# Expert loop of the MoE layer: ordering of the accumulator, the per-expert scalars and the trip boundary moved onto `s_acc` and a new `s_cur`

A Trainium2 kernel in raw Bass, reviewed for correctness before it was run.

## The reference

~~~python
import math, functools
import jax, jax.numpy as jnp
from jax import lax
import numpy as np
D_MODEL = 1024
BATCH = 1
SEQ = 128
DEPTH = 2
DEC_BATCH = 1
DEC_SEQ = 256
PAST_LEN = 128
GRID_W = 64
HEAD_DIM = 64
D_ATT = D_MODEL // 2
D_CMLP = D_MODEL // 4
D_CONV = D_MODEL - D_ATT - D_CMLP
D_MIX = D_ATT + D_CMLP + D_CONV
H_ATT = D_ATT // HEAD_DIM
H_CMLP = D_CMLP // HEAD_DIM
CHUNK = 128
CONV_W = 3
NA_KH = 8
NA_KW = 16
NA_QB = 16
NA_KB = 32
D_IN = 3 * D_ATT + 2 * D_CMLP + 3 * D_CONV
D_FF = 2816
N_EXPERTS = 8
TOP_K = 2
N_MOD = 6
EPS = 1e-6
NEG_INF = -1e30
N_DENSE = (DEPTH + 1) // 2
N_MOE = DEPTH // 2
kernel_name = "hybrid_natten_gmlp_shortconv_dit_step"
def rms_norm(x, g):
    xf = x.astype(jnp.float32)
    y = xf * lax.rsqrt(jnp.mean(xf * xf, axis=-1, keepdims=True) + EPS)
    return (y * g.astype(jnp.float32)).astype(x.dtype)
def ada_modulation(cvec, w, b):
    mod = jax.nn.silu(cvec) @ w + b
    return mod.reshape(cvec.shape[0], N_MOD, 1, D_MODEL)
def split_projection(p):
    sizes = [D_ATT] * 3 + [D_CMLP] * 2 + [D_CONV] * 3
    offs = [int(o) for o in np.cumsum(sizes)[:-1]]
    return jnp.split(p, offs, axis=-1)
def context_attention(q, k, v):
    s = jnp.einsum('bqhd,bkhd->bhqk', q, k).astype(jnp.float32) * (HEAD_DIM ** -0.5)
    p = jax.nn.softmax(s, axis=-1).astype(v.dtype)
    return jnp.einsum('bhqk,bkhd->bqhd', p, v)
def neighbourhood_attention(q, k, v, k_ctx, v_ctx, rpb):
    bsz, n, nh, dh = q.shape
    rows = n // GRID_W
    kh = min(NA_KH, rows)
    ncb = GRID_W // NA_QB
    r = jnp.arange(rows)
    row_start = jnp.clip(r - kh // 2, 0, rows - kh)
    row_idx = row_start[:, None] + jnp.arange(kh)
    qcol = jnp.arange(ncb)[:, None] * NA_QB + jnp.arange(NA_QB)
    kb0 = jnp.clip(jnp.arange(ncb) * NA_QB - NA_KW // 2, 0, GRID_W - NA_KB)
    col_idx = kb0[:, None] + jnp.arange(NA_KB)
    col_start = jnp.clip(qcol - NA_KW // 2, 0, GRID_W - NA_KW)
    kcol = col_idx[:, None, :]
    valid = (kcol >= col_start[:, :, None]) & (kcol < col_start[:, :, None] + NA_KW)
    kg = k.reshape(bsz, rows, GRID_W, nh, dh)
    vg = v.reshape(bsz, rows, GRID_W, nh, dh)
    ri = row_idx[:, :, None, None]
    ci = col_idx[None, None, :, :]
    kl = kg[:, ri, ci]
    vl = vg[:, ri, ci]
    qb = q.reshape(bsz, rows, ncb, NA_QB, nh, dh)
    scale = HEAD_DIM ** -0.5
    s_loc = jnp.einsum('brnqhd,brinkhd->bhrnqik', qb, kl).astype(jnp.float32) * scale
    dr_i = (row_idx - r[:, None]) + (NA_KH - 1)
    dc_i = jnp.clip(kcol - qcol[:, :, None] + (NA_KW - 1), 0, 2 * NA_KW - 2)
    bias = rpb[:, dr_i[:, None, None, :, None], dc_i[None, :, :, None, :]]
    s_loc = s_loc + bias[None].astype(jnp.float32)
    s_loc = jnp.where(valid[None, None, None, :, :, None, :], s_loc, NEG_INF)
    s_ctx = jnp.einsum('brnqhd,bkhd->bhrnqk', qb, k_ctx).astype(jnp.float32) * scale
    n_loc = kh * NA_KB
    s = jnp.concatenate([s_loc.reshape(bsz, nh, rows, ncb, NA_QB, n_loc), s_ctx], axis=-1)
    p = jax.nn.softmax(s, axis=-1).astype(v.dtype)
    p_loc = p[..., :n_loc].reshape(bsz, nh, rows, ncb, NA_QB, kh, NA_KB)
    p_ctx = p[..., n_loc:]
    o = (jnp.einsum('bhrnqik,brinkhd->brnqhd', p_loc, vl)
         + jnp.einsum('bhrnqk,bkhd->brnqhd', p_ctx, v_ctx))
    return o.reshape(bsz, n, nh, dh)
def chunk_gating_mlp(u, vm, g_v, w_s, b_s):
    bsz, n, _ = u.shape
    u = jax.nn.gelu(u)
    vm = rms_norm(jax.nn.gelu(vm), g_v)
    vc = vm.reshape(bsz, n // CHUNK, CHUNK, H_CMLP, HEAD_DIM)
    mixed = jnp.einsum('hpq,bcqhd->bcphd', w_s, vc) + b_s.T[None, None, :, :, None]
    return u * mixed.reshape(bsz, n, D_CMLP)
def short_gated_conv(bg, cg, hx, w_conv):
    z = cg * hx
    n = z.shape[1]
    pad = CONV_W // 2
    zp = jnp.pad(z, ((0, 0), (pad, pad), (0, 0)))
    y = sum(zp[:, j:j + n] * w_conv[:, j] for j in range(CONV_W))
    return bg * y
def token_mixer(h, w_in, w_out, g_v, w_s, b_s, w_conv, attend):
    bsz, n, _ = h.shape
    q, k, v, u, vm, bg, cg, hx = split_projection(h @ w_in)
    q = q.reshape(bsz, n, H_ATT, HEAD_DIM)
    k = k.reshape(bsz, n, H_ATT, HEAD_DIM)
    v = v.reshape(bsz, n, H_ATT, HEAD_DIM)
    o_att = attend(q, k, v).reshape(bsz, n, D_ATT)
    o_mlp = chunk_gating_mlp(u, vm, g_v, w_s, b_s)
    o_conv = short_gated_conv(bg, cg, hx, w_conv)
    y = jnp.concatenate([o_att, o_mlp, o_conv], axis=-1) @ w_out
    return y, k, v
def swiglu(x, w_gu, w_d):
    g, u = jnp.split(x @ w_gu, 2, axis=-1)
    return (jax.nn.silu(g) * u) @ w_d
def moe_swiglu(x, w_router, w_gu, w_d):
    t = x.reshape(-1, D_MODEL)
    logits = (t @ w_router).astype(jnp.float32)
    top_v, top_i = lax.top_k(logits, TOP_K)
    gates = jax.nn.softmax(top_v, axis=-1)
    combine = jnp.sum(jax.nn.one_hot(top_i, N_EXPERTS, dtype=jnp.float32) * gates[..., None], axis=-2)
    combine = combine.astype(x.dtype)
    out = jnp.zeros_like(t)
    for e in range(N_EXPERTS):
        out = out + combine[:, e:e + 1] * swiglu(t, w_gu[e], w_d[e])
    return out.reshape(x.shape)
def setup_inputs(seed: int = 0) -> dict:
    key = jax.random.key(seed)
    ks = jax.random.split(key, 24)
    nrm = lambda k, shape, s: jax.random.normal(k, shape, jnp.float32) * s
    cache_shape = (DEC_BATCH, DEPTH, PAST_LEN, H_ATT, HEAD_DIM)
    return {
        'x_prompt': nrm(ks[0], (BATCH, SEQ, D_MODEL), 1.0),
        'x_sample': nrm(ks[1], (DEC_BATCH, DEC_SEQ, D_MODEL), 1.0),
        'cache_k': nrm(ks[2], cache_shape, 1.0),
        'cache_v': nrm(ks[3], cache_shape, 1.0),
        'c': nrm(ks[4], (DEC_BATCH, D_MODEL), 1.0),
        'c_ctx': nrm(ks[5], (D_MODEL,), 1.0),
        'w_ada': nrm(ks[6], (DEPTH, D_MODEL, N_MOD * D_MODEL), 0.5 * D_MODEL ** -0.5),
        'b_ada': nrm(ks[7], (DEPTH, N_MOD * D_MODEL), 0.01),
        'norm_g': 1.0 + nrm(ks[8], (DEPTH, 4, D_MODEL), 0.01),
        'w_in': nrm(ks[9], (DEPTH, D_MODEL, D_IN), D_MODEL ** -0.5),
        'w_out': nrm(ks[10], (DEPTH, D_MIX, D_MODEL), D_MIX ** -0.5),
        'rpb': nrm(ks[11], (DEPTH, H_ATT, 2 * NA_KH - 1, 2 * NA_KW - 1), 0.1),
        'g_v': 1.0 + nrm(ks[12], (DEPTH, D_CMLP), 0.01),
        'w_s': nrm(ks[13], (DEPTH, H_CMLP, CHUNK, CHUNK), CHUNK ** -0.5),
        'b_s': 1.0 + nrm(ks[14], (DEPTH, H_CMLP, CHUNK), 0.01),
        'w_conv': nrm(ks[15], (DEPTH, D_CONV, CONV_W), CONV_W ** -0.5),
        'w_ffn_gu': nrm(ks[16], (N_DENSE, D_MODEL, 2 * D_FF), D_MODEL ** -0.5),
        'w_ffn_d': nrm(ks[17], (N_DENSE, D_FF, D_MODEL), D_FF ** -0.5),
        'w_router': nrm(ks[18], (N_MOE, D_MODEL, N_EXPERTS), D_MODEL ** -0.5),
        'w_moe_gu': nrm(ks[19], (N_MOE, N_EXPERTS, D_MODEL, 2 * D_FF), D_MODEL ** -0.5),
        'w_moe_d': nrm(ks[20], (N_MOE, N_EXPERTS, D_FF, D_MODEL), D_FF ** -0.5),
    }
def reference(x_prompt, x_sample, cache_k, cache_v, c, c_ctx, w_ada, b_ada, norm_g,
              w_in, w_out, rpb, g_v, w_s, b_s, w_conv, w_ffn_gu, w_ffn_d,
              w_router, w_moe_gu, w_moe_d):
    def run_layer(x, cvec, l, attend):
        mod = ada_modulation(cvec, w_ada[l], b_ada[l])
        sh_m, sc_m, gt_m, sh_f, sc_f, gt_f = (mod[:, i] for i in range(N_MOD))
        h = rms_norm(x, norm_g[l, 0]) * (1 + sc_m) + sh_m
        y, k, v = token_mixer(h, w_in[l], w_out[l], g_v[l], w_s[l], b_s[l], w_conv[l], attend)
        x = x + gt_m * rms_norm(y, norm_g[l, 1])
        h = rms_norm(x, norm_g[l, 2]) * (1 + sc_f) + sh_f
        if l % 2 == 0:
            f = swiglu(h, w_ffn_gu[l // 2], w_ffn_d[l // 2])
        else:
            f = moe_swiglu(h, w_router[l // 2], w_moe_gu[l // 2], w_moe_d[l // 2])
        x = x + gt_f * rms_norm(f, norm_g[l, 3])
        return x, k, v
    cvec_ctx = c_ctx[None]
    xp = x_prompt
    ks_list, vs_list = [], []
    for l in range(DEPTH):
        xp, k, v = run_layer(xp, cvec_ctx, l, context_attention)
        ks_list.append(k)
        vs_list.append(v)
    new_cache_k = jnp.stack(ks_list, axis=1)
    new_cache_v = jnp.stack(vs_list, axis=1)
    xs = x_sample
    for l in range(DEPTH):
        attend = functools.partial(neighbourhood_attention, k_ctx=cache_k[:, l], v_ctx=cache_v[:, l], rpb=rpb[l])
        xs, _, _ = run_layer(xs, c, l, attend)
    return (xp, xs, new_cache_k, new_cache_v)
_drawn_inputs = setup_inputs
def setup_inputs(seed=0):
    import zlib
    import numpy as np
    out = dict(_drawn_inputs(seed))
    spreads = {}
    factors = {'rpb': 200.0,
     'g_v': 141.561,
     'b_s': 200.0,
     'cache_k': 8.0,
     'cache_v': 5.527,
     'norm_g': 2.875}
    for name, (base, spread) in spreads.items():
        noise = np.random.default_rng([zlib.crc32(name.encode()), seed]).standard_normal(out[name].shape)
        drawn = base * np.exp(spread * noise) if base else spread * noise
        out[name] = __import__('jax').numpy.asarray(drawn.astype(out[name].dtype))
    for name, factor in factors.items():
        out[name] = (out[name] * factor).astype(out[name].dtype)
    return out
~~~

## The kernel before

This version passed the check below.

Parts that the change does not touch are left out, as marked.

~~~python
from contextlib import ExitStack
import concourse.bass as bass
from concourse import mybir
F32 = mybir.dt.float32
F32R = mybir.dt.float32r
I32 = mybir.dt.int32
U32 = mybir.dt.uint32
ALU = mybir.AluOpType
ACT = mybir.ActivationFunctionType
AX_X = mybir.AxisListType.X
P = 128
NT = 3
D = 1024
KT = D // P
DEPTH = 2
HD = 64
NH = 8
D_ATT, D_CM, D_CV = 512, 256, 256
D_IN = 3 * D_ATT + 2 * D_CM + 3 * D_CV
OQ, OK, OV = 0, D_ATT, 2 * D_ATT
OU = 3 * D_ATT
OVM = OU + D_CM
OB = OVM + D_CM
OC = OB + D_CV
OH = OC + D_CV
D_FF = 2816
FK = D_FF // P
NE = 8
N_MOD = 6
EPS = 1e-6
NEG = -1e30
GW = 64
KH, KW = 8, 16
NDR = 6
ROWS = 4
SCALE = HD ** -0.5
CHUNK = 2048
RAW = 3
SPL = 3
ADA_B = N_MOD * D // 512
WIN_B = 6
N_ADA, N_WIN, N_WOUT = 2 * ADA_B, 11, 4
GU_B = D_FF // 256
N_GU, N_WD = 2 * GU_B, FK // 2
N_FFN = N_GU + N_WD
# ... lines 46 to 49 left out
EXP0 = WOUT0[1] + N_WOUT
assert EXP0 % RAW == 0 and N_FFN % RAW == 0
def mix_col(kt):
    return [OQ, OQ + 128, OQ + 256, OQ + 384, OU, OU + 128, OB, OB + 128][kt]
def build(nc, x_prompt, x_sample, cache_k, cache_v, c, c_ctx, w_ada, b_ada, norm_g, w_in, w_out, rpb,
          g_v, w_s, b_s, w_conv, w_ffn_gu, w_ffn_d, w_router, w_moe_gu, w_moe_d,
          y_prompt, y_sample, new_k, new_v, x_park, rpb_pad):
    with ExitStack() as ctx:
        ctx.enter_context(nc.allow_non_contiguous_dma(reason="a few small vectors go to columns"))
        def sb(name, shape, dt=F32):
            return ctx.enter_context(nc.sbuf_tensor(name, shape, dt))
        def sem(name):
            return ctx.enter_context(nc.semaphore(name))
# ... lines 63 to 89 left out
        def at(name, off, shape, dt=F32):
# ... lines 91 to 93 left out
            end[0] = max(end[0], arena + off + n)
            assert arena + off + n <= nc.sbuf_usable_end, (name, arena + off + n, nc.sbuf_usable_end)
            return nc.alloc_sbuf_tensor_at(name, shape, dt, offset=arena + off)
        hf = at("hf", 0, [P, KT, NT * P])
# ... lines 98 to 121 left out
        permT = at("permT", 24576, [P, NT, NT * P], F32R)
        wr = at("wr", 33792, [P, KT, NE])
        lg = at("lg", 34048, [P, NT, NE])
        m8 = at("m8", 34144, [P, NT, NE])
        ix = at("ix", 34240, [P, NT, NE], U32)
        ixf = at("ixf", 34336, [P, NT, NE])
        hot = at("hot", 34432, [P, NT, NE])
        ge = at("ge", 34528, [P, NT, 4])
        hot1 = at("hot1", 34624, [P, NT, NE])
        rt = at("rt", 75264, [P, 3, NT, NE])
        cnt = at("cnt", 75264 + 288, [P, NE])
        ntile = at("ntile", 75264 + 320, [P, NE], I32)
        cur = at("cur", 75264 + 352, [P, 3, NT])
        ones = at("ones", 75904, [P, P])
        before = at("before", 76416, [P, P])
        pad = at("pad", 60416, [P, 127])
        ps = ctx.enter_context(nc.psum_tensor("ps", [P, 8, 512], F32))
# ... lines 139 to 184 left out
        s_sc = sem("s_sc")
        s_sm = sem("s_sm")
        s_ex = sem("s_ex")
        s_pt = sem("s_pt")
        s_ptc = sem("s_ptc")
        s_pv = sem("s_pv")
        s_o = sem("s_o")
        s_mt = sem("s_mt")
        s_mhi = sem("s_mhi")
        s_mlo = sem("s_mlo")
        s_y = sem("s_y")
        s_yc = sem("s_yc")
        s_gt = sem("s_gt")
        s_xr = sem("s_xr")
        s_gu = sem("s_gu")
        s_sg = sem("s_sg")
        s_pm = sem("s_pm")
        s_ht = sem("s_ht")
        s_hhi = sem("s_hhi")
        s_hlo = sem("s_hlo")
        s_yf = sem("s_yf")
        s_park = sem("s_park")
        s_back = sem("s_back")
        s_wr = sem("s_wr")
        s_bt = sem("s_bt")
        s_btc = sem("s_btc")
        s_lg = sem("s_lg")
        s_rt = sem("s_rt")
        s_rte = sem("s_rte")
        s_hot = sem("s_hot")
        s_tri = sem("s_tri")
        s_pos = sem("s_pos")
        s_nt = sem("s_nt")
        s_perm = sem("s_perm")
        s_ga = sem("s_ga")
        s_ghi = sem("s_ghi")
        s_glo = sem("s_glo")
        s_yhi = sem("s_yhi")
        s_ylo = sem("s_ylo")
        s_pmt = sem("s_pmt")
        s_pmc = sem("s_pmc")
        s_scm = sem("s_scm")
        s_acc = sem("s_acc")
        s_out = sem("s_out")
        N_CONST = 10
        UNITS = [(0, h) for h in range(NH)] + [(t, h) for t in (1, 2) for h in range(NH)]
        NU = len(UNITS)
        def chunk_src(n):
            def rows(w, k):
                w = w.rearrange("(k p) n -> p k n", p=P)
                return [w[:, 0:k // 2, :], w[:, k // 2:k, :]], k
            for l in range(DEPTH):
                if ADA0[l] <= n < ADA0[l] + N_ADA:
                    b, h = divmod(n - ADA0[l], 2)
                    return rows(w_ada[l, 512 * h:512 * h + 512, 512 * b:512 * b + 512], 4)
                if WIN0[l] <= n < WIN0[l] + N_WIN:
                    b, h = divmod(n - WIN0[l], 2)
                    if b == 5:
                        return rows(w_in[l, :, 2560:2816], 8)
                    return rows(w_in[l, 512 * h:512 * h + 512, 512 * b:512 * b + 512], 4)
                if WOUT0[l] <= n < WOUT0[l] + N_WOUT:
                    q = n - WOUT0[l]
                    return rows(w_out[l, 256 * q:256 * q + 256, :], 2)
            return ffn_src(w_ffn_gu[0], w_ffn_d[0], n - FFN0)
        def ffn_src(gu, dn, j):
            if j < N_GU:
                b, h = divmod(j, 2)
                v = gu.rearrange("(k p) n -> p k n", p=P)
                return [v[:, 4 * h:4 * h + 4, o + 256 * b:o + 256 * b + 256] for o in (0, D_FF)], 0
            q = j - N_GU
            v = dn.rearrange("(k p) n -> p k n", p=P)
            return [v[:, 2 * q:2 * q + 1, :], v[:, 2 * q + 1:2 * q + 2, :]], 2
        def raw_parts(i, k):
            if k == 0:
                v = raw[i][:, :].rearrange("p (k n) -> p k n", k=4)
                return [v[:, :, 0:256], v[:, :, 256:512]]
            v = raw[i][:, :].rearrange("p (k n) -> p k n", k=k)
            return [v[:, 0:k // 2, :], v[:, k // 2:k, :]]
        class Chain:
            def __init__(self, eng, s):
                self.eng, self.s, self.n, self.base = eng, s, 0, 0
            def __call__(self, ins):
                self.n += 1
                ins.then_inc(self.s, 1)
                self.eng.wait_ge(self.s, self.base + self.n)
        block = ctx.enter_context(nc.Block())
        @block.sync
        def _(sp):
            def load(n):
                if n >= RAW:
                    sp.wait_ge(s_lo, n - RAW + 1)
                src, k = chunk_src(n)
                for to, of in zip(raw_parts(n % RAW, k), src):
                    sp.dma_start(to, of).then_inc(s_raw[n % RAW], 16)
            sp.dma_start(sil[:, :, 0], c_ctx.rearrange("(k p) -> p k", p=P)).then_inc(s_c, 16)
            sp.dma_start(sil[:, :, 1], c[0].rearrange("(k p) -> p k", p=P)).then_inc(s_c, 16)
            for n in range(RAW):
                load(n)
            sp.dma_start(x[:, 0, :], x_prompt[0]).then_inc(s_x, 16)
            sp.dma_start(x[:, 1:3, :], x_sample[0].rearrange("(t p) d -> p t d", p=P)).then_inc(s_x, 16)
            for n in range(RAW, EXP0):
                load(n)
            with sp.Fori(0, NE) as e:
                gu = w_moe_gu[0, bass.ds(e, 1), :, :].rearrange("e k n -> (e k) n")
                dn = w_moe_d[0, bass.ds(e, 1), :, :].rearrange("e k n -> (e k) n")
                for j in range(N_FFN):
                    sp.wait_ge(s_lo, e * N_FFN + (EXP0 + j - RAW + 1))
                    src, k = ffn_src(gu, dn, j)
                    for to, of in zip(raw_parts(j % RAW, k), src):
                        sp.dma_start(to, of).then_inc(s_raw[j % RAW], 16)
        @block.gpsimd
        def _(pool):
            chain = Chain(pool, s_po)
            for l in range(DEPTH):
                for i in range(2):
# ... lines 300 to 305 left out
            chain(pool.memset(win_mask[:, :], 0.0))
            const(pool.iota(iota[:, :], [[1, NT * P]], base=0, channel_multiplier=0,
                            allow_small_or_imprecise_dtypes=True))
            const(pool.affine_select(out=ident[:, :], in_=ident[:, :], compare_op=ALU.not_equal, fill=1.0,
                                     base=0, pattern=[[-1, P]], channel_multiplier=1))
            for i, base in enumerate((1, -1, -(P - 1), P - 1)):
                const(pool.affine_select(out=shift[:, i, :], in_=shift[:, i, :], compare_op=ALU.not_equal,
                                         fill=1.0, base=base, pattern=[[-1, P]], channel_multiplier=1))
            for o in (0, 64):
                chain(pool.affine_select(out=sel[:, :], in_=sel[:, :], compare_op=ALU.not_equal, fill=1.0,
                                         base=-o, pattern=[[-32, 2]], channel_multiplier=1))
            for g in range(2):
                const(pool.tensor_copy(selb[:, g, :], sel[:, g:g + 1].to_broadcast([P, P])))
            for o in (0, GW):
                m = win_mask[o:o + GW, 0:GW - KW]
                chain(pool.affine_select(out=m, in_=m, compare_op=ALU.is_ge, fill=NEG, base=KW // 2,
                                         pattern=[[1, GW - KW]], channel_multiplier=-1))
                m = win_mask[o:o + GW, KW:GW]
                const(pool.affine_select(out=m, in_=m, compare_op=ALU.is_ge, fill=NEG, base=KW // 2 - 1 - KW,
                                         pattern=[[-1, GW - KW]], channel_multiplier=1))
            for l in range(DEPTH):
# ... lines 327 to 343 left out
                    pool.dma_start(pad[7 * h:7 * h + 7, 48:79], rpb[l, h, 4:11, :]).then_inc(s_pad, 16)
                pool.wait_ge(s_pad, (16 * NH + 16) * (l + 1) - 16)
                pool.dma_start(rpb_pad[l], pad[0:56, :].rearrange("p (a k) -> p a k", a=1).to_broadcast([56, GW, 127])
                               ).then_inc(s_pad, 16)
                pool.wait_ge(s_pad, (16 * NH + 16) * (l + 1))
                for h in range(NH):
                    for r2 in range(2):
                        o = rpb_pad[l].offset + (7 * h + 1 - r2) * GW * 127 + GW - 1
                        pool.dma_start(bias[GW * r2:GW * r2 + GW, h, :].rearrange("p (m k) -> p m k", m=NDR),
                                       bass.AP(rpb_pad.tensor, o, [[126, GW], [GW * 127, NDR], [1, GW]])
                                       ).then_inc(s_ld[l][0], 16)
                pool.dma_start(ws[:, :, :], w_s[l].rearrange("h p q -> p h q")).then_inc(s_ld[l][1], 16)
                pool.dma_start(gvb[:, :], bass.AP(g_v.tensor, g_v[l].offset, [[0, P], [1, D_CM]])
                               ).then_inc(s_ld[l][2], 16)
                pool.dma_start(bs[:, :], b_s[l].rearrange("h p -> p h")).then_inc(s_ld[l][2], 16)
                pool.dma_start(wcb[:, :, :].rearrange("p c j -> p (c j)"),
                               bass.AP(w_conv.tensor, w_conv[l].offset, [[0, P], [1, 3 * D_CV]])
                               ).then_inc(s_ld[l][3], 16)
                pool.dma_start(cv[:, :], cache_v[0, l].rearrange("p h d -> p (h d)")).then_inc(s_ld[l][5], 16)
                for b in range(2, ADA_B):
                    brow(b)
                pool.wait_ge(s_modc, l + 1)
                pool.dma_start(ck[:, :], cache_k[0, l].rearrange("p h d -> p (h d)")).then_inc(s_ld[l][4], 16)
            pool.wait_ge(s_xr, 9)
            pool.dma_start(x_park.rearrange("(t p) d -> p t d", p=P), x[:, :, :]).then_inc(s_park, 16)
            pool.dma_start(wr[:, :, :], w_router[0].rearrange("(k p) e -> p k e", p=P)).then_inc(s_wr, 16)
            chain(pool.memset(ones[:, :], 1.0))
            chain(pool.memset(before[:, :], 1.0))
            pool.affine_select(out=before[:, :], in_=before[:, :], compare_op=ALU.is_gt, fill=0.0, base=0,
                               pattern=[[1, P]], channel_multiplier=-1).then_inc(s_tri, 1)
            pool.wait_ge(s_acc, NT * NE)
            pool.wait_ge(s_park, 16)
            pool.dma_start(x[:, :, :], x_park.rearrange("(t p) d -> p t d", p=P)).then_inc(s_back, 16)
        @block.scalar
        def _(act):
            chain = Chain(act, s_ac)
            state = {"n": 0}
            def split(n, j=None):
                s = (n if j is None else j) % SPL
                if j is None:
                    act.wait_ge(s_raw[s], 32 * (n // RAW + 1))
                    if n >= SPL:
                        act.wait_ge(s_pe, n - SPL + 1)
                else:
                    e = n
                    act.wait_ge(s_raw[s], e * (32 * N_FFN // RAW) + 32 * ((EXP0 + j) // RAW + 1))
                    act.wait_ge(s_pe, e * N_FFN + (EXP0 + j - SPL + 1))
                act.activation(whi[s][:, :], raw[s][:, :], ACT.Copy).then_inc(s_hi, 1)
            def upto(n):
                while state["n"] <= min(n, EXP0 + 1):
                    split(state["n"])
                    state["n"] += 1
            def rms(r, src, width):
                for t in range(NT):
                    ins = act.activation(src[1][t], src[0][t], ACT.Square, accum_out=ss[:, r, t:t + 1])
                ins.then_inc(s_ss, 1)
                act.wait_ge(s_ms, r + 1)
                act.activation(ss[:, r, :], rs[:, r, :], ACT.Sqrt).then_inc(s_sq, 1)
            def norm(s, l, half):
                r = 5 * l + 3 * half
                if s:
                    act.wait_ge(s_xr, 3 * s)
                else:
                    act.wait_ge(s_x, 32)
                if half == 0:
                    act.wait_ge(s_modc, l + 1)
                rms(r, ([x[:, t, :] for t in range(NT)], [f[:, t, :] for t in range(NT)]), D)
                act.wait_ge(s_modc, l + 1)
                for kt in range(KT):
                    act.wait_ge(s_tr, KT * s + kt + 1)
                    p6 = ps[:, 6 + kt % 2, :]
                    sh, sc = modc[:, 2 * half, kt, :], modc[:, 2 * half + 1, kt, :]
                    act.activation(hf[:, kt, 0:P], p6[:, 0:P], ACT.Identity, bias=sh[:, 0:1], scale=sc[:, 0:1])
                    ins = act.activation(hf[:, kt, P:3 * P], p6[:, P:3 * P], ACT.Identity,
                                         bias=sh[:, 1:2], scale=sc[:, 1:2])
                    ins.then_inc(s_hf, 1)
                    if s == 3:
                        continue
                    act.wait_ge(s_hf, KT * s + kt + 1)
                    act.activation(xhi[:, kt, :], hf[:, kt, :], ACT.Copy).then_inc(s_xhi, 1)
            def residual(s, l, half, n_next):
                r = 5 * l + 2 + 2 * half
                if s < 3:
                    for t in range(NT):
                        if t < NT - 1:
                            act.wait_ge(s_y, 2 * s + t + 1)
                        else:
                            act.wait_ge(s_pe, (WOUT0[l] + N_WOUT) if half == 0 else FFN0 + N_FFN)
                        act.activation(f[:, t, :], ps[:, 2 * t:2 * t + 2, :].rearrange("p a n -> p (a n)"),
                                       ACT.Copy).then_inc(s_yc, 1)
                    act.wait_ge(s_yc, NT * (s + 1))
                else:
                    act.wait_ge(s_acc, NT * NE)
                flat = hf[:, :, :].rearrange("p a n -> p (a n)")
                junk = [flat[:, D * t:D * t + D] for t in range(NT)]
                rms(r, ([f[:, t, :] for t in range(NT)], junk), D)
            act.wait_ge(s_c, 32)
            chain(act.activation(sil[:, :, :], sil[:, :, :], ACT.Silu))
            act.activation(silh[:, :, :], sil[:, :, :], ACT.Copy).then_inc(s_sil, 1)
            def ffn(T, k, n0, e=None):
                def ahead(j):
                    if e is None:
                        upto(n0 + j)
                    else:
                        while state["j"] <= min(j, N_FFN - 1):
                            split(e, state["j"])
                            state["j"] += 1
                state["j"] = 2
                def hi(b):
                    for i in range(2):
                        act.wait_ge(s_ht, k * 2 * GU_B + 2 * b + i + 1)
                        act.activation(hhi[:, 2 * b + i, 0:P * T], ps[:, 6 + i, 0:P * T], ACT.Copy
                                       ).then_inc(s_hhi, 1)
                for b in range(GU_B):
                    ahead(2 * b + 3)
                    if e is None:
                        act.wait_ge(s_pe, n0 + 2 * b + 2)
                    else:
                        act.wait_ge(s_pe, e * N_FFN + (EXP0 + 2 * b + 2))
                    if b:
                        act.wait_ge(s_ht, k * 2 * GU_B + 2 * b)
                    for t in range(T):
                        ins = act.activation(pg[:, t, :], ps[:, 2 * t + b % 2, 0:256], ACT.Silu)
# ... lines 467 to 561 left out
            with act.Fori(0, NE) as e:
                T = act.value_load(ntile[0:1, bass.ds(e, 1)], min_val=1, max_val=3)
                with act.If(T < 2):
                    expert(1, e)
                with act.Else():
                    with act.If(T < 3):
                        expert(2, e)
                    with act.Else():
                        expert(3, e)
                with act.If(e < NE - 1):
                    split(e + 1, 0)
                    split(e + 1, 1)
# ... lines 574 to 580 left out
        def _(dve):
# ... lines 582 to 620 left out
                    dve.tensor_tensor(x[:, t, :], x[:, t, :], f[:, t, :], ALU.add).then_inc(s_xr, 1)
            dve.wait_ge(s_sil, 1)
            chain(dve.tensor_tensor(sill[:, :, :], sil[:, :, :], silh[:, :, :].bitcast(F32), ALU.subtract))
            def ffn(T, k, n0, e=None):
                def ahead(j):
                    if e is None:
                        upto(n0 + j)
                    else:
                        while state["j"] <= min(j, N_FFN - 1):
                            split(e, state["j"])
                            state["j"] += 1
                state["j"] = 2
                def lo(b):
                    for i in range(2):
                        dve.wait_ge(s_hhi, k * 2 * GU_B + 2 * b + i + 1)
                        dve.tensor_tensor(hlo[:, 2 * b + i, 0:P * T], ps[:, 6 + i, 0:P * T],
                                          hhi[:, 2 * b + i, 0:P * T].bitcast(F32), ALU.subtract).then_inc(s_hlo, 1)
                for b in range(GU_B):
                    ahead(2 * b + 3)
                    dve.wait_ge(s_sg, k * GU_B + b + 1)
                    for t in range(T):
                        ins = dve.tensor_tensor(pg[:, t, :], pg[:, t, :], ps[:, 2 * t + b % 2, 256:512], ALU.mult)
                    ins.then_inc(s_pm, 1)
                    if b:
                        lo(b - 1)
                lo(GU_B - 1)
                for j in range(N_GU, N_FFN):
                    ahead(j)
            def expert(T, e):
                k = e + 1
                for t in range(NT):
                    ins = dve.tensor_scalar(perm[:, t, 0:P * T], iota[:, 0:P * T], cur[:, 1, t:t + 1],
                                            cur[:, 2, t:t + 1], ALU.is_equal, ALU.mult)
                ins.then_inc(s_perm, 1)
                for kt in range(KT):
                    dve.wait_ge(s_ghi, e * KT + kt + 1)
                    dve.tensor_tensor(xlo[:, kt, 0:P * T], ps[:, 6 + kt % 2, 0:P * T],
                                      xhi[:, kt, 0:P * T].bitcast(F32), ALU.subtract).then_inc(s_glo, 1)
                ffn(T, k, None, e)
                dve.wait_ge(s_yhi, e + 1)
                for t in range(T):
                    ins = dve.tensor_tensor(ylo[:, t, :], ps[:, 2 * t:2 * t + 2, :].rearrange("p a n -> p (a n)"),
                                            yhi[:, t, :].bitcast(F32), ALU.subtract)
                ins.then_inc(s_ylo, 1)
            for l in range(DEPTH):
                if l:
                    dve.wait_ge(s_xr, 6)
                for i in range(4):
                    src = silh[:, :, :].bitcast(F32) if i < 2 else sill[:, :, :]
                    g = i % 2
                    ins = dve.tensor_copy(cS[:, :, 32 * i:32 * i + 32], src[:, :, g:g + 1].to_broadcast([P, KT, 32]))
                ins.then_inc(s_cs, 1)
                dve.wait_ge(s_gb, 32 * (l + 1))
                for b in range(ADA_B):
                    upto(ADA0[l] + min(2 * b + 3, N_ADA - 1))
                    mod, h = divmod(b, 2)
                    dve.wait_ge(s_pe, ADA0[l] + 2 * b + 2)
                    dve.wait_ge(s_brow[b % 2], 16 * (ADA_B // 2 * l + b // 2 + 1))
                    row = f[:, 2, 512 * (b % 2):512 * (b % 2) + 512]
                    if mod in (2, 5):
                        gate = (gate_m if mod == 2 else gate_f)[:, 512 * h:512 * h + 512]
# ... lines 682 to 785 left out
                    upto(ADA0[1] + 1)
                    residual(1, 0, 1)
            dve.wait_ge(s_lg, 1)
            for t in range(NT):
                chain(dve.tensor_copy(lg[:, t, :], ps[:, t, 0:NE]))
                chain(dve.max(m8[:, t, :], lg[:, t, :]))
                ins = dve.tensor_tensor(ge[:, t, 0:1], m8[:, t, 1:2], m8[:, t, 0:1], ALU.subtract)
            ins.then_inc(s_rt, 1)
            for t in range(NT):
                chain(dve.max_index(ix[:, t, :], m8[:, t, :], lg[:, t, :]))
                chain(dve.tensor_copy(ixf[:, t, :], ix[:, t, :]))
            dve.wait_ge(s_rte, 1)
            for t in range(NT):
                chain(dve.tensor_scalar(ge[:, t, 2:3], ge[:, t, 1:2], 1.0, None, ALU.add))
                chain(dve.reciprocal(ge[:, t, 2:3], ge[:, t, 2:3]))
                chain(dve.tensor_tensor(ge[:, t, 3:4], ge[:, t, 1:2], ge[:, t, 2:3], ALU.mult))
                chain(dve.tensor_scalar(hot[:, t, :], iota[:, 0:NE], ixf[:, t, 0:1], None, ALU.is_equal))
                chain(dve.tensor_scalar(hot1[:, t, :], iota[:, 0:NE], ixf[:, t, 1:2], None, ALU.is_equal))
                chain(dve.tensor_scalar(rt[:, 0, t, :], hot1[:, t, :], ge[:, t, 3:4], None, ALU.mult))
                chain(dve.scalar_tensor_tensor(out=rt[:, 0, t, :], in0=hot[:, t, :], scalar=ge[:, t, 2:3],
                                               in1=rt[:, 0, t, :], op0=ALU.mult, op1=ALU.add))
                ins = dve.tensor_tensor(rt[:, 2, t, :], hot[:, t, :], hot1[:, t, :], ALU.add)
            ins.then_inc(s_hot, 1)
            dve.wait_ge(s_pos, 1)
            for t in range(NT):
                chain(dve.tensor_copy(rt[:, 1, t, :], ps[:, t, 64:64 + NE]))
            chain(dve.tensor_scalar(cnt[:, :], ps[:, 3, 0:NE], float(P), None, ALU.is_gt))
            chain(dve.tensor_scalar(lg[:, 0, :], ps[:, 3, 0:NE], float(2 * P), 1.0, ALU.is_gt, ALU.add))
            dve.tensor_tensor(ntile[:, :], cnt[:, :], lg[:, 0, :], ALU.add).then_inc(s_nt, 1)
            dve.wait_ge(s_nt, 1)
            chain(dve.memset(f[:, :, :], 0.0))
            upto(EXP0 + 1)
            c0 = chain.n
            PER = 1
            with dve.Fori(0, NE) as e:
                chain.base, chain.n = e * PER + c0, 0
                T = dve.value_load(ntile[0:1, bass.ds(e, 1)], min_val=1, max_val=3)
                for i in range(3):
                    for t in range(NT):
                        ins = dve.tensor_copy(cur[:, i, t:t + 1], rt[:, i, t, bass.ds(e, 1)])
                chain(ins)
                with dve.If(T < 2):
                    expert(1, e)
                with dve.Else():
                    with dve.If(T < 3):
                        expert(2, e)
                    with dve.Else():
                        expert(3, e)
                for t in range(NT):
                    dve.wait_ge(s_scm, e * NT + t + 1)
                    dve.scalar_tensor_tensor(out=f[:, t, :], in0=ps[:, 2 * t:2 * t + 2, :].rearrange("p a n -> p (a n)"),
                                             scalar=cur[:, 0, t:t + 1], in1=f[:, t, :], op0=ALU.mult, op1=ALU.add
                                             ).then_inc(s_acc, 1)
                dve.wait_ge(s_acc, e * NT + NT)
                assert chain.n == PER
                with dve.If(e < NE - 1):
                    split(e + 1, 0)
                    split(e + 1, 1)
            chain.base, chain.n = 0, c0 + NE * PER
            residual(3, 1, 1)
        @block.tensor
        def _(pe):
            def three(out, a_hi, a_lo, w_hi, w_lo, start, stop):
                pe.matmul(out, a_hi, w_hi, start=start, stop=False)
                pe.matmul(out, a_hi, w_lo, start=False, stop=False)
                return pe.matmul(out, a_lo, w_hi, start=False, stop=stop)
            def halves(n, k):
                return (whi[n % SPL][:, :].rearrange("p (k n) -> p k n", k=k),
                        wlo[n % SPL][:, :].rearrange("p (k n) -> p k n", k=k))
            def ada(l):
                pe.wait_ge(s_cs, l + 1)
                def turn(b):
                    mod, h = divmod(b, 2)
                    if mod in (2, 5):
                        return
                    m = [0, 1, None, 2, 3][mod]
                    pe.wait_ge(s_modr, ADA_B * l + b + 1)
                    for j in range(4):
                        o = 16 * m + 2 * (4 * h + j)
                        ins = pe.matmul(ps[:, 2, o:o + 2], modrow[:, b % 2, P * j:P * j + P], sel[:, :],
                                        start=True, stop=True)
                    ins.then_inc(s_colmm, 1)
                for b in range(ADA_B):
                    if b >= 2:
                        pe.wait_ge(s_modr, ADA_B * l + b - 1)
                    for h in range(2):
                        n = ADA0[l] + 2 * b + h
                        pe.wait_ge(s_lo, n + 1)
                        hi, lo = halves(n, 4)
# ... lines 875 to 997 left out
                    if kt >= 2:
                        pe.wait_ge(s_mlo, KT * l + kt - 1)
                    o = mix_col(kt)
                    for t in range(NT):
                        ins = pe.transpose(ps[:, 6 + kt % 2, P * t:P * t + P], pr[:, t, o:o + P], ident[:, :])
                    ins.then_inc(s_mt, 1)
            def down(T, hi_of, lo_of, n0, nk, wait, s_done):
                for q in range(nk // 2):
                    wait(q)
                    hi, lo = halves(n0 + q, 2)
                    for t in range(T):
                        for k in range(2):
                            kt = 2 * q + k
                            for h in range(2):
                                o = slice(512 * h, 512 * h + 512)
                                ins = three(ps[:, 2 * t + h, :], hi_of[:, kt, P * t:P * t + P],
                                            lo_of[:, kt, P * t:P * t + P], hi[:, k, o], lo[:, k, o],
                                            kt == 0, kt == nk - 1)
                        if q == nk // 2 - 1 and t < NT - 1 and s_done is not None:
                            ins.then_inc(s_done, 1)
                    pe_done(ins)
            def wout(l):
                def wait(q):
                    pe.wait_ge(s_lo, WOUT0[l] + q + 1)
                    pe.wait_ge(s_mlo, KT * l + 2 * q + 2)
                down(NT, xhi, xlo, WOUT0[l], KT, wait, s_y)
            def gates(s, gate):
                if s < 3:
                    pe.wait_ge(s_yc, NT * s + 2)
                else:
                    pe.wait_ge(s_acc, NT * NE)
                for g in range(2):
                    for h in range(2):
                        ins = pe.matmul(ps[:, 2 * g + h, :], selb[:, g, :], gate[:, 512 * h:512 * h + 512],
                                        start=True, stop=True)
                    ins.then_inc(s_gt, 1)
            def ffn(T, k, n0, e=None):
                def wait_lo(j):
                    if e is None:
                        pe.wait_ge(s_lo, n0 + j + 1)
                    else:
                        pe.wait_ge(s_lo, e * N_FFN + (EXP0 + j + 1))
                m0 = n0 if e is None else 0
                def turn(b):
                    pe.wait_ge(s_pm, k * GU_B + b + 1)
                    for i in range(2):
                        if b:
                            pe.wait_ge(s_hlo, k * 2 * GU_B + 2 * (b - 1) + i + 1)
                        for t in range(T):
                            ins = pe.transpose(ps[:, 6 + i, P * t:P * t + P], pg[:, t, P * i:P * i + P], ident[:, :])
                        ins.then_inc(s_ht, 1)
                for b in range(GU_B):
                    if b >= 2:
                        pe.wait_ge(s_pm, k * GU_B + b - 1)
                    for h in range(2):
                        wait_lo(2 * b + h)
                        hi, lo = halves(m0 + 2 * b + h, 4)
                        for t in range(T):
                            for kk in range(4):
                                kt = 4 * h + kk
                                ins = three(ps[:, 2 * t + b % 2, :], xhi[:, kt, P * t:P * t + P],
                                            xlo[:, kt, P * t:P * t + P], hi[:, kk, :], lo[:, kk, :],
                                            kt == 0, kt == KT - 1)
                        pe_done(ins)
                    if b:
                        turn(b - 1)
                turn(GU_B - 1)
                def wait(q):
                    wait_lo(N_GU + q)
                    pe.wait_ge(s_hlo, k * 2 * GU_B + 2 * q + 2)
                down(T, hhi, hlo, m0 + N_GU, FK, wait, None if e is not None else s_y)
            def expert(T, e):
                k = e + 1
                pe.wait_ge(s_perm, e + 1)
                for kt in range(KT):
                    if kt >= 2:
                        pe.wait_ge(s_glo, e * KT + kt - 1)
                    for t in range(NT):
                        ins = pe.matmul(ps[:, 6 + kt % 2, 0:P * T], x[:, t, P * kt:P * kt + P], perm[:, t, 0:P * T],
                                        start=(t == 0), stop=(t == NT - 1))
                    ins.then_inc(s_ga, 1)
                pe.wait_ge(s_glo, e * KT + KT)
                ffn(T, k, None, e)
                for t in range(T):
                    if t >= 2:
                        pe.wait_ge(s_pmc, e * NT + 1)
                    for i in range(NT):
                        ins = pe.transpose(ps[:, 6 + t % 2, P * i:P * i + P], perm[:, i, P * t:P * t + P], ident[:, :])
                    ins.then_inc(s_pmt, 1)
                pe.wait_ge(s_ylo, e + 1)
                pe.wait_ge(s_pmc, e * NT + NT)
                if T < NT:
                    pe.sem_inc(s_pmt, NT - T)
                for i in range(NT):
                    for h in range(2):
                        for t in range(T):
                            a, o = permT[:, t, P * i:P * i + P], slice(512 * h, 512 * h + 512)
                            pe.matmul(ps[:, 2 * i + h, :], a, yhi[:, t, o], start=(t == 0), stop=False)
                            ins = pe.matmul(ps[:, 2 * i + h, :], a, ylo[:, t, o], start=False, stop=(t == T - 1))
                    ins.then_inc(s_scm, 1)
                pe.wait_ge(s_acc, e * NT + NT)
            pe.wait_ge(s_const, N_CONST)
            for l in range(DEPTH):
                ada(l)
                norm(2 * l)
                win(l)
                mixer(l)
                wout(l)
                gates(2 * l, gate_m)
                norm(2 * l + 1)
                if l == 0:
                    pe.wait_ge(s_xlo, KT * 2)
                    ffn(NT, 0, FFN0)
                    gates(1, gate_f)
            for i in range(6):
                t, h = divmod(i, 2)
                pe.wait_ge(s_hf, KT * 4)
                if i >= 2:
                    pe.wait_ge(s_btc, i - 1)
                for j in range(4):
                    ins = pe.transpose(ps[:, 6 + i % 2, P * j:P * j + P], hf[:, 4 * h + j, P * t:P * t + P], ident[:, :])
                ins.then_inc(s_bt, 1)
            pe.wait_ge(s_wr, 16)
            for t in range(NT):
                for kt in range(KT):
                    ins = pe.matmul(ps[:, t, 0:NE], hf[:, kt, P * t:P * t + P], wr[:, kt, :],
                                    start=(kt == 0), stop=(kt == KT - 1))
            ins.then_inc(s_lg, 1)
            pe.wait_ge(s_hot, 1)
            pe.wait_ge(s_tri, 1)
            for t in range(NT):
                for i in range(t + 1):
                    pe.matmul(ps[:, t, 64:64 + NE], ones[:, :] if i < t else before[:, :], rt[:, 2, i, :],
                              start=(i == 0), stop=(i == t))
            for t in range(NT):
                ins = pe.matmul(ps[:, 3, 0:NE], ones[:, :], rt[:, 2, t, :], start=(t == 0), stop=(t == NT - 1))
            ins.then_inc(s_pos, 1)
            pe.wait_ge(s_btc, 6)
            pe.wait_ge(s_nt, 1)
            with pe.Fori(0, NE) as e:
                T = pe.value_load(ntile[0:1, bass.ds(e, 1)], min_val=1, max_val=3)
# ... lines 1139 to 1146 left out
_INS = ['x_prompt', 'x_sample', 'cache_k', 'cache_v', 'c', 'c_ctx', 'w_ada', 'b_ada', 'norm_g', 'w_in', 'w_out',
        'rpb', 'g_v', 'w_s', 'b_s', 'w_conv', 'w_ffn_gu', 'w_ffn_d', 'w_router', 'w_moe_gu', 'w_moe_d']
_OUTS = [(1, P, D), (1, 2 * P, D), (1, DEPTH, P, NH, HD), (1, DEPTH, P, NH, HD)]
def kernel(**inputs):
# ... lines 1151 to 1155 left out
    for name in _INS:
        a = _np.ascontiguousarray(inputs[name])
        arrays[f"in_{name}_dram"] = a
        args.append(nc.dram_tensor(f"in_{name}_dram", a.shape, mybir.dt.from_np(a.dtype), kind="ExternalInput").ap())
    for i, shape in enumerate(_OUTS):
        args.append(nc.dram_tensor(f"out_{i}_dram", shape, F32, kind="ExternalOutput").ap())
    args.append(nc.dram_tensor("x_park", (NT * P, D), F32, kind="Internal").ap())
    args.append(nc.dram_tensor("rpb_pad", (DEPTH, 7 * NH, GW, 127), F32, kind="Internal").ap())
# ... lines 1164 to 1167 left out
~~~

## The change

The change removes stalls at the end of each expert trip. The vector engine no longer waits for its own accumulations before it splits the next expert's first weights, and the tensor engine no longer waits for them after its scatter matmuls. The clearing of `f` becomes the first count on `s_acc`, so one threshold, `e * NT + 1`, says that `f` is ready for trip `e`. The copies into `cur` get a semaphore of their own, and `Chain` loses the `base` offset it needed inside the loop.

~~~diff
--- before.py
+++ after.py
@@ -211,8 +211,9 @@
         s_lg = sem("s_lg")
         s_rt = sem("s_rt")
         s_rte = sem("s_rte")
         s_hot = sem("s_hot")
+        s_cur = sem("s_cur")
         s_tri = sem("s_tri")
         s_pos = sem("s_pos")
         s_nt = sem("s_nt")
         s_perm = sem("s_perm")
@@ -261,13 +262,13 @@
             v = raw[i][:, :].rearrange("p (k n) -> p k n", k=k)
             return [v[:, 0:k // 2, :], v[:, k // 2:k, :]]
         class Chain:
             def __init__(self, eng, s):
-                self.eng, self.s, self.n, self.base = eng, s, 0, 0
+                self.eng, self.s, self.n = eng, s, 0
             def __call__(self, ins):
                 self.n += 1
                 ins.then_inc(self.s, 1)
-                self.eng.wait_ge(self.s, self.base + self.n)
+                self.eng.wait_ge(self.s, self.n)
         block = ctx.enter_context(nc.Block())
         @block.sync
         def _(sp):
             def load(n):
@@ -370,9 +371,9 @@
             chain(pool.memset(ones[:, :], 1.0))
             chain(pool.memset(before[:, :], 1.0))
             pool.affine_select(out=before[:, :], in_=before[:, :], compare_op=ALU.is_gt, fill=0.0, base=0,
                                pattern=[[1, P]], channel_multiplier=-1).then_inc(s_tri, 1)
-            pool.wait_ge(s_acc, NT * NE)
+            pool.wait_ge(s_acc, NT * NE + 1)
             pool.wait_ge(s_park, 16)
             pool.dma_start(x[:, :, :], x_park.rearrange("(t p) d -> p t d", p=P)).then_inc(s_back, 16)
         @block.scalar
         def _(act):
@@ -432,9 +433,9 @@
                         act.activation(f[:, t, :], ps[:, 2 * t:2 * t + 2, :].rearrange("p a n -> p (a n)"),
                                        ACT.Copy).then_inc(s_yc, 1)
                     act.wait_ge(s_yc, NT * (s + 1))
                 else:
-                    act.wait_ge(s_acc, NT * NE)
+                    act.wait_ge(s_acc, NT * NE + 1)
                 flat = hf[:, :, :].rearrange("p a n -> p (a n)")
                 junk = [flat[:, D * t:D * t + D] for t in range(NT)]
                 rms(r, ([f[:, t, :] for t in range(NT)], junk), D)
             act.wait_ge(s_c, 32)
@@ -647,8 +648,9 @@
                 for j in range(N_GU, N_FFN):
                     ahead(j)
             def expert(T, e):
                 k = e + 1
+                dve.wait_ge(s_cur, e + 1)
                 for t in range(NT):
                     ins = dve.tensor_scalar(perm[:, t, 0:P * T], iota[:, 0:P * T], cur[:, 1, t:t + 1],
                                             cur[:, 2, t:t + 1], ALU.is_equal, ALU.mult)
                 ins.then_inc(s_perm, 1)
@@ -812,19 +814,17 @@
             chain(dve.tensor_scalar(cnt[:, :], ps[:, 3, 0:NE], float(P), None, ALU.is_gt))
             chain(dve.tensor_scalar(lg[:, 0, :], ps[:, 3, 0:NE], float(2 * P), 1.0, ALU.is_gt, ALU.add))
             dve.tensor_tensor(ntile[:, :], cnt[:, :], lg[:, 0, :], ALU.add).then_inc(s_nt, 1)
             dve.wait_ge(s_nt, 1)
-            chain(dve.memset(f[:, :, :], 0.0))
+            dve.memset(f[:, :, :], 0.0).then_inc(s_acc, 1)
             upto(EXP0 + 1)
-            c0 = chain.n
-            PER = 1
             with dve.Fori(0, NE) as e:
-                chain.base, chain.n = e * PER + c0, 0
                 T = dve.value_load(ntile[0:1, bass.ds(e, 1)], min_val=1, max_val=3)
+                dve.wait_ge(s_acc, e * NT + 1)
                 for i in range(3):
                     for t in range(NT):
                         ins = dve.tensor_copy(cur[:, i, t:t + 1], rt[:, i, t, bass.ds(e, 1)])
-                chain(ins)
+                ins.then_inc(s_cur, 1)
                 with dve.If(T < 2):
                     expert(1, e)
                 with dve.Else():
                     with dve.If(T < 3):
@@ -835,14 +835,11 @@
                     dve.wait_ge(s_scm, e * NT + t + 1)
                     dve.scalar_tensor_tensor(out=f[:, t, :], in0=ps[:, 2 * t:2 * t + 2, :].rearrange("p a n -> p (a n)"),
                                              scalar=cur[:, 0, t:t + 1], in1=f[:, t, :], op0=ALU.mult, op1=ALU.add
                                              ).then_inc(s_acc, 1)
-                dve.wait_ge(s_acc, e * NT + NT)
-                assert chain.n == PER
                 with dve.If(e < NE - 1):
                     split(e + 1, 0)
                     split(e + 1, 1)
-            chain.base, chain.n = 0, c0 + NE * PER
             residual(3, 1, 1)
         @block.tensor
         def _(pe):
             def three(out, a_hi, a_lo, w_hi, w_lo, start, stop):
@@ -1024,9 +1021,9 @@
             def gates(s, gate):
                 if s < 3:
                     pe.wait_ge(s_yc, NT * s + 2)
                 else:
-                    pe.wait_ge(s_acc, NT * NE)
+                    pe.wait_ge(s_acc, NT * NE + 1)
                 for g in range(2):
                     for h in range(2):
                         ins = pe.matmul(ps[:, 2 * g + h, :], selb[:, g, :], gate[:, 512 * h:512 * h + 512],
                                         start=True, stop=True)
@@ -1076,8 +1073,9 @@
                         ins = pe.matmul(ps[:, 6 + kt % 2, 0:P * T], x[:, t, P * kt:P * kt + P], perm[:, t, 0:P * T],
                                         start=(t == 0), stop=(t == NT - 1))
                     ins.then_inc(s_ga, 1)
                 pe.wait_ge(s_glo, e * KT + KT)
+                pe.wait_ge(s_acc, e * NT + 1)
                 ffn(T, k, None, e)
                 for t in range(T):
                     if t >= 2:
                         pe.wait_ge(s_pmc, e * NT + 1)
@@ -1094,9 +1092,8 @@
                             a, o = permT[:, t, P * i:P * i + P], slice(512 * h, 512 * h + 512)
                             pe.matmul(ps[:, 2 * i + h, :], a, yhi[:, t, o], start=(t == 0), stop=False)
                             ins = pe.matmul(ps[:, 2 * i + h, :], a, ylo[:, t, o], start=False, stop=(t == T - 1))
                     ins.then_inc(s_scm, 1)
-                pe.wait_ge(s_acc, e * NT + NT)
             pe.wait_ge(s_const, N_CONST)
             for l in range(DEPTH):
                 ada(l)
                 norm(2 * l)
~~~

## The check

The check is the build for the chip, then a run in the instruction-level simulator with its race detector on. The run must end, and the outputs must be finite and agree with the reference within bounds. The ways it can end:

A. it passes
B. a data race: two accesses to the same memory (SBUF, PSUM or DRAM) that nothing orders, a PSUM bank conflict among them
C. a semaphore race: a wait that different increments can meet, or an increment or clear that is not ordered with a wait and can change what the wait sees
D. deadlock or hang: instructions wait on each other for ever, whether the build finds the cycle, the simulator stops, or the run times out
E. NaN or inf turns up in an output or on the way
F. wrong values: finite, but they differ from the reference by more than the check allows
G. a read of memory that was never written or still holds another tile's data, or an access out of bounds
H. the build refuses the kernel: no space, an operand or instruction that the hardware rules do not allow, or a check of the builder such as low-precision accumulation
I. the chip stops the program with an error

## The review, before the run

**Count of `s_acc`.** The memset adds 1 and each trip adds NT = 3, so it holds 3e + 1 before trip e's accumulations and ends at 25. The three final waits shown (Pool reload of `x`, ACT `residual`, PE `gates`) all moved to `NT * NE + 1` = 25. An unmoved 24 would have let the last `f[:, 2, :]` race. All increments come from DVE in program order, so no other increment can meet a wait early.

**`f`: memset, then accumulation.** The memset can now be in flight past `upto(EXP0 + 1)`, which touches at most raw, hi and lo weights. Trip 0 runs `dve.wait_ge(s_acc, e * NT + 1)`, which is ≥ 1, before anything touches `f`. In trip e the same wait covers the accumulations of trip e-1.

**`cur`.** It is overwritten after that wait, so the `scalar_tensor_tensor` reads of `cur[:, 0, ...]` are finished. The `perm` reads of `cur[:, 1]` and `cur[:, 2]` finished earlier, through `s_perm`, PE, `s_scm` and `s_acc`. The last copy increments `s_cur`, and every branch calls `expert`, which opens with `dve.wait_ge(s_cur, e + 1)`. There is one increment per trip. Only the ninth copy signals, exactly as `chain(ins)` did.

**Removed PE wait (the place that deserves the least trust).** PE's trip e+1 starts with `value_load` of the constant `ntile`, then waits for `s_perm` ≥ e+2. DVE issues that `perm` write only after waiting `s_acc` ≥ 3(e+1) + 1 and then `s_cur`. So the gather into banks 6 and 7 already follows all three accumulations. The FFN matmuls into banks 0 to 5, which DVE was reading, also follow `pe.wait_ge(s_acc, e * NT + 1)`. That wait is redundant but correct.

**Banks 6 and 7.** The permutation transposes of trip e are consumed before `pe.wait_ge(s_pmc, e * NT + NT)`, which stays. Next-trip gather is safe.

**`perm` overwritten.** DVE has seen all three `s_scm` counts of trip e, and PE issues those after its last transpose of `perm`. Safe.

**Reused arena buffers.** The offsets suggest that `yhi`, `ylo` and `permT` share space with `hhi`. ACT writes `xhi` or `hhi` in trip e+1 only after a PE signal of trip e+1 (`s_ga`, `s_ht`). PE gives that signal after trip e's scatter matmuls, and matmuls complete in order, as the Trainium skill's tensor engine page states. The removed wait was not needed here.

**DVE splits.** `split(e + 1, 0)` and `split(e + 1, 1)` now overlap the last accumulation. They touch raw, `whi` and `wlo`, none of which is `f`, `cur` or PSUM.

**After the loop.** DVE no longer waits for `s_acc` itself before `residual(3, 1, 1)`. The DVE body is partly left out. It needs the row statistics, which ACT signals on `s_ss` after waiting `s_acc` ≥ 25. The gate rows on `s_gt` also come after PE waits for 25, so the read of `f` is ordered either way. ACT's junk writes over `hf` also follow 25, hence after the last scatter.

**`Chain`.** No chained call remains in the DVE loop shown. The memset and the `cur` copies left both the semaphore and `chain.n`, so later chained waits agree without `base`.

**Deadlock.** DVE's next-trip splits need ACT, which needs loads and `s_pe` counts from trip e. PE's wait on `s_perm` therefore closes no cycle. The new PE wait asks for counts DVE reached before `perm`.

**Build and numerics.** One more semaphore fits. Waits with `e * NT + k` were used before. Arithmetic, shapes and operands are unchanged.

What remains is an unshifted `s_acc` wait, or other reliance on the old waits, in the omitted lines.

A 0.90, B 0.04, C 0.015, D 0.015, E 0.005, F 0.01, G 0.005, H 0.005, I 0.005

Forecast: A.

## The result

The version passed the check.

## An earlier try

An earlier version of this change failed with a data race:

~~~text
RaceCondition: Single-core race (core 0)
WRITE(cur_86) without proper synchronization with prior op READ(cur_86) which is DVE instruction #769, but this WRITE is only synchronized with DVE instructions through #768.
Prior Instruction I-5731 : DVE TensorScalarPtr wait:S[s_scm]>=R[DVE_tmp_5727] out=[dt.float32@f_set:[[3072, 128], [1, 1024]]] in=[dt.float32@ps_set:[[4096, 128], [1, 1024]], dt.float32@cur_86_set:[[9, 128], [1, 1]], dt.float32@f_set:[[3072, 128], [1, 1024]]] op0=AluOpType.mult reverse0=False op1=AluOpType.add reverse1=False apply_transpose=False is_tensor_scalar_addr=False is_scalar_tensor_tensor=True is_tensor_tensor_scan=False negate_second_output=False  update:S[s_acc]++1
Current Instruction I-4704 : DVE TensorCopy out=[dt.float32@cur_86_set:[[9, 128], [1, 1]]] in=[dt.float32@rt_83_set:R[DVE_tmp_4705][[72, 128], [1, 1]]] 
~~~

From that version to this one:

~~~diff
--- before.py
+++ after.py
@@ -206,18 +206,19 @@
         s_park = sem("s_park")
         s_back = sem("s_back")
         s_wr = sem("s_wr")
         s_bt = sem("s_bt")
         s_btc = sem("s_btc")
         s_lg = sem("s_lg")
         s_rt = sem("s_rt")
         s_rte = sem("s_rte")
         s_hot = sem("s_hot")
+        s_cur = sem("s_cur")
         s_tri = sem("s_tri")
         s_pos = sem("s_pos")
         s_nt = sem("s_nt")
         s_perm = sem("s_perm")
         s_ga = sem("s_ga")
         s_ghi = sem("s_ghi")
         s_glo = sem("s_glo")
         s_yhi = sem("s_yhi")
         s_ylo = sem("s_ylo")
@@ -256,23 +257,23 @@
             return [v[:, 2 * q:2 * q + 1, :], v[:, 2 * q + 1:2 * q + 2, :]], 2
         def raw_parts(i, k):
             if k == 0:
                 v = raw[i][:, :].rearrange("p (k n) -> p k n", k=4)
                 return [v[:, :, 0:256], v[:, :, 256:512]]
             v = raw[i][:, :].rearrange("p (k n) -> p k n", k=k)
             return [v[:, 0:k // 2, :], v[:, k // 2:k, :]]
         class Chain:
             def __init__(self, eng, s):
-                self.eng, self.s, self.n, self.base = eng, s, 0, 0
+                self.eng, self.s, self.n = eng, s, 0
             def __call__(self, ins):
                 self.n += 1
                 ins.then_inc(self.s, 1)
-                self.eng.wait_ge(self.s, self.base + self.n)
+                self.eng.wait_ge(self.s, self.n)
         block = ctx.enter_context(nc.Block())
         @block.sync
         def _(sp):
             def load(n):
                 if n >= RAW:
                     sp.wait_ge(s_lo, n - RAW + 1)
                 src, k = chunk_src(n)
                 for to, of in zip(raw_parts(n % RAW, k), src):
                     sp.dma_start(to, of).then_inc(s_raw[n % RAW], 16)
@@ -642,18 +643,19 @@
                         ins = dve.tensor_tensor(pg[:, t, :], pg[:, t, :], ps[:, 2 * t + b % 2, 256:512], ALU.mult)
                     ins.then_inc(s_pm, 1)
                     if b:
                         lo(b - 1)
                 lo(GU_B - 1)
                 for j in range(N_GU, N_FFN):
                     ahead(j)
             def expert(T, e):
                 k = e + 1
+                dve.wait_ge(s_cur, e + 1)
                 for t in range(NT):
                     ins = dve.tensor_scalar(perm[:, t, 0:P * T], iota[:, 0:P * T], cur[:, 1, t:t + 1],
                                             cur[:, 2, t:t + 1], ALU.is_equal, ALU.mult)
                 ins.then_inc(s_perm, 1)
                 for kt in range(KT):
                     dve.wait_ge(s_ghi, e * KT + kt + 1)
                     dve.tensor_tensor(xlo[:, kt, 0:P * T], ps[:, 6 + kt % 2, 0:P * T],
                                       xhi[:, kt, 0:P * T].bitcast(F32), ALU.subtract).then_inc(s_glo, 1)
                 ffn(T, k, None, e)
@@ -809,45 +811,40 @@
             dve.wait_ge(s_pos, 1)
             for t in range(NT):
                 chain(dve.tensor_copy(rt[:, 1, t, :], ps[:, t, 64:64 + NE]))
             chain(dve.tensor_scalar(cnt[:, :], ps[:, 3, 0:NE], float(P), None, ALU.is_gt))
             chain(dve.tensor_scalar(lg[:, 0, :], ps[:, 3, 0:NE], float(2 * P), 1.0, ALU.is_gt, ALU.add))
             dve.tensor_tensor(ntile[:, :], cnt[:, :], lg[:, 0, :], ALU.add).then_inc(s_nt, 1)
             dve.wait_ge(s_nt, 1)
             dve.memset(f[:, :, :], 0.0).then_inc(s_acc, 1)
             upto(EXP0 + 1)
-            c0 = chain.n
-            PER = 1
             with dve.Fori(0, NE) as e:
-                chain.base, chain.n = e * PER + c0, 0
                 T = dve.value_load(ntile[0:1, bass.ds(e, 1)], min_val=1, max_val=3)
+                dve.wait_ge(s_acc, e * NT + 1)
                 for i in range(3):
                     for t in range(NT):
                         ins = dve.tensor_copy(cur[:, i, t:t + 1], rt[:, i, t, bass.ds(e, 1)])
-                chain(ins)
+                ins.then_inc(s_cur, 1)
                 with dve.If(T < 2):
                     expert(1, e)
                 with dve.Else():
                     with dve.If(T < 3):
                         expert(2, e)
                     with dve.Else():
                         expert(3, e)
-                dve.wait_ge(s_acc, e * NT + 1)
                 for t in range(NT):
                     dve.wait_ge(s_scm, e * NT + t + 1)
                     dve.scalar_tensor_tensor(out=f[:, t, :], in0=ps[:, 2 * t:2 * t + 2, :].rearrange("p a n -> p (a n)"),
                                              scalar=cur[:, 0, t:t + 1], in1=f[:, t, :], op0=ALU.mult, op1=ALU.add
                                              ).then_inc(s_acc, 1)
-                assert chain.n == PER
                 with dve.If(e < NE - 1):
                     split(e + 1, 0)
                     split(e + 1, 1)
-            chain.base, chain.n = 0, c0 + NE * PER
             residual(3, 1, 1)
         @block.tensor
         def _(pe):
             def three(out, a_hi, a_lo, w_hi, w_lo, start, stop):
                 pe.matmul(out, a_hi, w_hi, start=start, stop=False)
                 pe.matmul(out, a_hi, w_lo, start=False, stop=False)
                 return pe.matmul(out, a_lo, w_hi, start=False, stop=stop)
             def halves(n, k):
                 return (whi[n % SPL][:, :].rearrange("p (k n) -> p k n", k=k),
~~~

## Which parts matter

Each of these was run through the same check:

- the change without its part at lines 816 to 826 (from `chain(dve.memset(f[:, :, :], 0.0))`) of the kernel before: deadlocked ("DeadlockException: Deadlock detected! / simulate(): machine quiescent with 33 timeline(s) still parked — deadlock: /   core 0 I-1063: parked on SemWait { wait: SyncWait { sync_type: semaphore, id: 203, ant_name: Some("s_acc"), wait_mode: sem_ge_imm, wait_value: Some(25), wait_reg: None }, receive_overhead_ns: 8 }")
- the change without its part at lines 1028 to 1098 (from `pe.wait_ge(s_acc, NT * NE)`) of the kernel before: passed the check

## Why

**`cur` between trips.** This was the riskiest place, and the earlier try decides it. In program order a DVE trip is: the copies into `cur`, `expert`, then three `scalar_tensor_tensor` calls that read `scalar=cur[:, 0, t:t + 1]`.

In the earlier try `dve.wait_ge(s_acc, e * NT + 1)` stood after `expert`, and nothing replaced the removed `dve.wait_ge(s_acc, e * NT + NT)`. The next trip's copies were then unordered against those reads. The detector reported "WRITE(cur_86) without proper synchronization with prior op READ(cur_86)", both on DVE. Program order on one engine was not accepted as ordering.

The passing version has the same wait before the copies. The memset gives 1 and each trip gives 3, so trip e waits for 3e + 1, which is every accumulation through trip e-1. That closes the race.

**`cur` within a trip.** `ins.then_inc(s_cur, 1)` on the last copy and `dve.wait_ge(s_cur, e + 1)` in `expert` replace the chained wait. There is one increment per trip, and all three branches of T call `expert`.

**`f`.** The memset adds the first count, and trip 0 waits for 1 before it accumulates. Later trips wait for the preceding accumulation of each row through the same line.

**PSUM banks 0 to 5.** DVE reads them in its accumulations, and PE's next FFN and scatter matmuls overwrite them. PE's `expert` opens with `pe.wait_ge(s_perm, e + 1)`. DVE writes `perm` only after its `s_acc` wait and its `s_cur` wait, so `s_perm` carries the order to PE.

The run without the part from line 1028 to 1098 supports this. It lacked `pe.wait_ge(s_acc, e * NT + 1)` and kept the old `e * NT + NT`, which after the shift covers only two of the trip's three accumulations. It passed. The third accumulation reads banks 4 and 5, which the FFN writes only when T is 3 and the scatter matmuls write in every trip. In the earlier try the DVE wait came after `perm`.

**Final thresholds.** `s_acc` ends at 25. That same run left `gates` at 24 and passed. By then the last trip's t = 0 and t = 1 accumulations are done. `gates` writes banks 0 to 3, and the outstanding t = 2 reads banks 4 and 5. ACT's `residual` is different because it reads `f[:, 2, :]`; leaving it at 24 would leave the last accumulation unordered (not run).

**The counts belong together.** In the run without the part at lines 816 to 826, a wait for `s_acc` at 25 was parked. Three of the waits shown ask for 25, on Pool, ACT and PE, and all stand outside DVE's expert loop. The increments come from DVE's accumulations, which in each trip follow `expert` and its opening wait on `s_cur`.

With that part out, nothing increments `s_cur`, so by the code DVE stops in trip 0 before it accumulates. The waiters for 25 therefore wait on DVE, and DVE waits for an increment no instruction makes. Even without that, `s_acc` would stay at 0: the memset no longer counts, and PE would stop in trip 0 at `pe.wait_ge(s_acc, e * NT + 1)`, ahead of the scatter matmuls that DVE's accumulations wait for. The run does not separate these two causes.

**Not settled.** No run tests `s_cur` alone or the removal of DVE's end-of-trip wait alone. The values of T taken are not shown, so neither are the `expert` branches that ran. Whether the change saves time was not run.

## On a chip

The pass does not show how the dense completion increments of several engines behave on silicon: the Trainium skill's "VectorE: DVE Perf Modes" page describes a trn2 bug in which a high rate of such increments from one engine can deadlock another, and advises spacing them. Speed on the chip, and the bank-level timing of any `expert` branch this input did not take, rest on nothing shown.

## The review in hindsight

The forecast was right. The deciding step was to place DVE's `s_acc` wait ahead of the `cur` copies and then follow it through `s_perm` to PE. That covered the race of the earlier try, and it called the new PE wait "redundant but correct", which agrees with the run that lacked it.

One sentence was too broad: "An unmoved 24 would have let the last `f[:, 2, :]` race." It was said of all three final waits without checking what each one guards. `gates` writes banks 0 to 3 and does not read `f`, and the run that left it at 24 passed. Pool's wait guards the reload of `x`, which no accumulation touches. The sentence holds only for ACT's `residual`.

The least trust went to the removed PE wait, whereas the place that had failed in the earlier try was `cur`. The review's order argument for `cur` was nevertheless complete.

## What to carry to other kernels

When a wait at the end of a loop trip is removed, list every buffer the last instructions of the trip read as well as write, small scalar operands included, and check that a wait still orders each of them before the first conflicting access, read or write, in the next trip. Instructions on one engine can still need that wait: the earlier try raced on `cur` with both accesses on DVE. When an extra increment shifts a semaphore's count, recompute each threshold from what that particular wait guards, and treat the increments and their waits as one piece, since the run without the new increments deadlocked.
